# A change to a kernel

A Trainium2 kernel in Tile. Each change is traced through the code before it is run; then its result is given, and at the end why.

## The inputs

From the reference program:

~~~python
D_MODEL = 1024
BATCH = 1
SEQ = 256
DEPTH = 1
MOBA_HEADS = 8
MOBA_HEAD_DIM = 64
MOBA_WIDTH = MOBA_HEADS * MOBA_HEAD_DIM
MOBA_ROT_DIM = MOBA_HEAD_DIM // 4
MOBA_BLOCK = 256
MOBA_TOPK = 3
MOBA_Q_CHUNK = 128
MLA_HEADS = 8
MLA_NOPE = 64
MLA_ROPE = 32
MLA_V = 64
MLA_Q_LORA = 384
MLA_KV_LORA = 256
MLA_WIDTH = MLA_HEADS * MLA_V
MLA_Q_BLOCK = 128
ROPE_THETA = 500000.0
D_FF = 4 * D_MODEL
EPS = 1e-6
IN_WIDTH = 3 * MOBA_WIDTH + MLA_Q_LORA + MLA_KV_LORA + MLA_ROPE + 2 * D_MODEL
D_MIX = D_MODEL
D_A = D_MIX // 2
D_B = D_MIX - D_A
A_GROUPS = 8
A_GROUP_DIM = D_A // A_GROUPS
CHUNK = 128
B_HEADS = 8
HEAD_DIM = D_B // B_HEADS
DILATED_BRANCHES = ((128, 1), (512, 4), (2048, 16))
ROPE_THETA_2 = 10000.0
D_IN = 2 * D_A + 3 * D_B
N_KEYS = 128
N_EXPERTS = N_KEYS * N_KEYS
PEER_HEADS = 8
PEER_TOPK = 16
D_KEY = 256
PEER_TOKEN_BLOCK = 128
_drawn_inputs = setup_inputs
def setup_inputs(seed=0):
    out = dict(first_inputs(seed))
    for name, value in second_inputs(seed + 1).items():
        if name != "x":
            out[name + "_2"] = value
    return out
def setup_inputs(seed=0):
    import zlib
    import numpy as np
    out = dict(_drawn_inputs(seed))
    spreads = {}
    factors = {'b_gate': 8.0,
     'norm1_g_2': 3.334,
     'ln_v_g_2': 18.437,
     'ln_v_b_2': 17.411,
     'b_spatial_2': 18.636,
     'out_norm_a_g_2': 20.526,
     'out_norm_b_g_2': 18.256,
     'norm2_g_2': 14.881,
     'final_norm_g_2': 8.361}
    for name, (base, spread) in spreads.items():
        noise = np.random.default_rng([zlib.crc32(name.encode()), seed]).standard_normal(out[name].shape)
        drawn = base * np.exp(spread * noise) if base else spread * noise
        out[name] = __import__('jax').numpy.asarray(drawn.astype(out[name].dtype))
    for name, factor in factors.items():
        out[name] = (out[name] * factor).astype(out[name].dtype)
    return out
~~~

## The kernel

This version passes the check below. Parts that the changes do not touch are left out, as marked.

~~~python
from contextlib import ExitStack
import numpy as np
import concourse.bass as bass
import concourse.tile as tile
from concourse import mybir
from concourse._compat import with_exitstack
F32 = mybir.dt.float32
F32R = mybir.dt.float32r
I32 = mybir.dt.int32
U32 = mybir.dt.uint32
AF = mybir.ActivationFunctionType
OP = mybir.AluOpType
AX = mybir.AxisListType
PSUM = bass.MemoryType.PSUM
DRAM = bass.MemoryType.DRAM
P = 128
S = 256
TB = 2
D = 1024
KB = 8
EPS = 1e-6
NEG = -1.0e30
LOW = -3.0e38
NE = 16384
# ... lines 25 to 31 stand in the diff
C_R2 = C_DIL + 512
C_FREQ = C_R2 + 128
C_I50 = C_FREQ + 24
C_TOK = C_I50 + 50
C_N = C_TOK + 2
STAIR = [(0, 0, 1, 16), (16, 1, 1, 8), (24, 2, 1, 5), (29, 3, 1, 4), (33, 4, 1, 3), (36, 5, 3, 2), (42, 8, 8, 1)]
NCAND = 50
W1_BLOCKS = [(1536, 384), (1920, 288), (0, 512), (512, 512), (1024, 512)]
def constants():
    c = np.zeros((P, C_N), np.float32)
    q = np.arange(P)[:, None]
    k = np.arange(P)[None, :]
    c[:, C_CAUS + 128:C_CAUS + 256] = np.where(k <= q, 0.0, NEG)
    for tb in range(TB):
        i = tb * P + np.arange(P)[:, None]
# ... lines 47 to 50 left out
    for tb in range(TB):
# ... lines 52 to 59 left out
    c[:, C_TOK + 1] = P + np.arange(P)
    return c
@with_exitstack
def block_kernel(ctx: ExitStack, tc: tile.TileContext, a, out, dbg=None):
    nc = tc.nc
    vec, act, pe, pool = nc.vector, nc.scalar, nc.tensor, nc.gpsimd
    const = ctx.enter_context(tc.tile_pool(name="const", bufs=1))
    ring = ctx.enter_context(tc.tile_pool(name="ring", bufs=1))
    small = ctx.enter_context(tc.tile_pool(name="small", bufs=4))
    hp = ctx.enter_context(tc.tile_pool(name="hp", bufs=1))
    ps = ctx.enter_context(tc.tile_pool(name="ps", bufs=1, space=PSUM))
    dram = ctx.enter_context(tc.tile_pool(name="dram", bufs=1, space=DRAM))
    xres = dram.tile([P, TB, D], F32, name="xres")
    gd = dram.tile([NE * S, 1], F32, name="gd")
    def dump(name, t):
        if dbg and name in dbg:
# ... lines 76 to 96 stand in the diff
        return got
# ... lines 98 to 104 stand in the diff
        if line[0]:
# ... lines 106 to 111 stand in the diff
        matmul(p, xl, yh, False, last)
    def split(p, h, l):
        act.activation(h, p, AF.Copy)
        vec.tensor_tensor(l, p, h.bitcast(F32), op=OP.subtract)
    def acc(shape):
        return ps.tile(shape, F32, name="acc", bufs=4)
    def mid(shape):
        return ps.tile(shape, F32, name="mid", bufs=2)
    def tps(shape):
        return ps.tile(shape, F32, name="tps", bufs=2)
    def rsqrt(s0, s1=0.0):
        x, x2, y, t, z = (small.tile([P, 1], F32, name=f"rs_{n}") for n in ("x", "x2", "y", "t", "z"))
        c = 0.375 * 0.375
        vec.tensor_scalar(x, s0, EPS, s1, op0=OP.add, op1=OP.add)
        vec.tensor_scalar(y.bitcast(I32), x.bitcast(I32), -0.5, float(0x5F3759DF), op0=OP.mult, op1=OP.add)
        vec.tensor_scalar(t, y, x, y, op0=OP.mult, op1=OP.mult)
        vec.tensor_scalar(t, t, -10.0 / 3.0, t, op0=OP.add, op1=OP.mult)
        vec.tensor_scalar(y, t, 5.0, y, op0=OP.add, op1=OP.mult)
        vec.tensor_scalar(x2, x, c, None, op0=OP.mult)
        vec.tensor_scalar(t, y, x2, y, op0=OP.mult, op1=OP.mult)
        vec.tensor_scalar(z, y, c, None, op0=OP.mult)
        vec.tensor_scalar(t, t, -10.0 / 3.0, t, op0=OP.add, op1=OP.mult)
        vec.tensor_scalar(z, t, 5.0, z, op0=OP.add, op1=OP.mult)
        return z
    def rstd(srcs, junk, n):
        s = small.tile([P, 2], F32, name="ssq")
        for i, src in enumerate(srcs):
            act.activation(junk[:, i * 512:i * 512 + src.shape[1]], src, AF.Square, scale=float(n) ** -0.5,
                           accum_out=s[:, i:i + 1])
        return rsqrt(s[:, 0:1], s[:, 1:2] if len(srcs) > 1 else 0.0)
    def parts(pl=hp):
        return (pl.tile([P, TB, KB, P], F32R, name="hh"), pl.tile([P, TB, KB, P], F32R, name="hl"))
    def gain_row(pl, name, n, tag="gain"):
        g = pl.tile([P, n], F32, name=tag, bufs=2 if tag == "gain" else 1)
        ap = a[name]
        act.dma_start(out=g[:, :n], in_=bass.AP(tensor=ap.tensor, offset=ap.offset, ap=[[0, P], [1, n]]))
        return g[:, :n]
    def transpose_split(src, nk, dsth, dstl):
        for k0 in range(0, nk, 4):
# ... lines 151 to 165 stand in the diff
        for b in range(2):
            c = slice(b * 512, (b + 1) * 512)
            vec.scalar_tensor_tensor(y[:, c], pp[b], r, gain[:, c], op0=OP.mult, op1=OP.mult)
            vec.tensor_tensor(x[:, c], x[:, c], y[:, c], op=OP.add)
    def project(xh, xl, nk, blocks):
        for _ in projecting(xh, xl, nk, blocks):
            pass
    def projecting(xh, xl, nk, blocks, step=1):
        got = []
        for name, u0, units, w, emit in blocks:
            ws = []
            for n, pieces in enumerate(units):
                for (h, l), c in zip(weights(name, u0 + n, pieces), pieces):
                    ws += [(h[:, j:j + w], l[:, j:j + w]) for j in range(0, c, w)]
            got.append((ws, w, emit))
        for tb in range(TB):
            for ws, w, emit in got:
                p = acc([P, 512])
# ... lines 184 to 189 stand in the diff
    def rows_product(xh, xl, name, done):
        ws = [w for u in range(4) for w in weights(name, u)]
        for tb in range(TB):
            pp = [acc([P, 512]) for b in range(2)]
            for k in range(KB):
# ... lines 195 to 200 stand in the diff
            pass
    def stations(name, u, xh, xl, tile_, done):
        w = weights(name, u)
        p = tile_([P, 2, S])
        for n in range(2):
            for k in range(KB):
# ... lines 207 to 212 stand in the diff
    def rope(dst, src, cos, sin, nh, half, wk):
        c = cos.unsqueeze(1).to_broadcast([P, nh, half])
        s = sin.unsqueeze(1).to_broadcast([P, nh, half])
        x1, x2 = src[:, :, :half], src[:, :, half:]
        for d, y1, y2, op in ((dst[:, :, :half], x1, x2, OP.subtract), (dst[:, :, half:], x2, x1, OP.add)):
            t = wk.tile([P, 2, 8, 32], F32, name="rope_t", bufs=2)
            ta, tb_ = t[:, 0, :nh, :half], t[:, 1, :nh, :half]
            vec.tensor_tensor(ta, y1, c, op=OP.mult)
            vec.tensor_tensor(tb_, y2, s, op=OP.mult)
            vec.tensor_tensor(d, ta, tb_, op=op)
    def attention(wk, heads, masks, causal, filler):
        keys = [P if causal and tb == 0 else S for tb in range(TB)]
        cols = [slice(tb * keys[0], tb * keys[0] + keys[tb]) for tb in range(TB)]
        blocks = [(0, 0), (0, 1), (1, 1)] if causal else [(0, 0), (0, 1), (1, 0), (1, 1)]
        sm, po = {}, {}
        def scores_(i):
            q, k, v, scale, done = heads[i]
# ... lines 230 to 232 left out
            r = small.tile([P, TB], F32, name="at_r")
            for tb in range(TB):
                matmul(p[:, cols[tb]], q[:, tb, :], k[:, :keys[tb] // P, :], True, True)
            for tb in range(TB):
                vec.tensor_tensor_reduce(s[:, cols[tb]], p[:, cols[tb]], masks[tb], 1.0, LOW, op0=OP.add, op1=OP.max,
                                         accum_out=m[:, tb:tb + 1])
            vec.tensor_scalar(m, m, -scale, None, op0=OP.mult)
            for tb in range(TB):
                act.activation(s[:, cols[tb]], s[:, cols[tb]], AF.Exp, bias=m[:, tb:tb + 1], scale=scale,
                               accum_out=r[:, tb:tb + 1])
            vec.reciprocal(r, r)
            for tb in range(TB):
                vec.tensor_scalar(s[:, cols[tb]], s[:, cols[tb]], r[:, tb:tb + 1], None, op0=OP.mult)
        def turned(i):
            s = sm[i]
# ... lines 248 to 254 stand in the diff
            q, k, v, scale, done = heads[i]
            if i % 2 == 0:
                po[0] = acc([P, S])
            o, st = po[0][64 * (i % 2):64 * (i % 2) + 64], sm.pop(i)
            matmul(o, v(0), st[:, 0:2, :], True, False)
            if causal:
                matmul(o[:, P:], v(1), st[:, 2, :], False, True)
            else:
# ... lines 263 to 269 stand in the diff
            next(filler, None)
            turned(i)
            if i + 2 < len(heads):
# ... lines 273 to 288 stand in the diff
        c = float(np.sqrt(2.0 / np.pi))
        y = wk.tile([P, 512], F32, name="at_s", bufs=3)
        x = wk.tile([P, 4, P], F32, name="at_t", bufs=2).rearrange("p a b -> p (a b)")
        act.activation(y, p, AF.Square)
        act.activation(x, p, AF.Copy)
        vec.tensor_scalar(y, y, 0.044715, 1.0, op0=OP.mult, op1=OP.add)
        vec.tensor_tensor(y, y, x, op=OP.mult)
        act.activation(y, y, AF.Tanh, scale=c)
        vec.tensor_scalar(y, y, 0.5, 0.5, op0=OP.mult, op1=OP.add)
        vec.tensor_tensor(dst, y, x, op=OP.mult)
    p1 = ExitStack()
    xp = p1.enter_context(tc.tile_pool(name="xp", bufs=1))
    x = [xp.tile([P, D], F32, name=f"x{tb}") for tb in range(TB)]
    nc.sync.dma_start(out=x[0], in_=a["x"][0])
    g_pre = gain_row(xp, "g_pre_mix", D)
    ident = const.tile([P, P], F32, name="ident")
    act.dma_start(out=ident, in_=a["ident"])
    nc.sync.dma_start(out=x[1], in_=a["x"][1])
    b1 = ExitStack()
    wk = b1.enter_context(tc.tile_pool(name="wk1", bufs=1))
    b1b = ExitStack()
# ... lines 310 to 316 stand in the diff
    act.dma_start(out=tok, in_=a["consts"][:, C_I50:])
    post = const.tile([P, TB], I32, name="post")
    act.dma_start(out=post, in_=a["positions"])
    bgate = const.tile([P, 16], F32, name="bgate")
    act.dma_start(out=bgate, in_=a["b_gate"])
    gq = gain_row(wk, "g_q_norm", 384, tag="gq")
    gkv = gain_row(wk, "g_kv_norm", 256, tag="gkv")
    cqh = wkb.tile([P, TB, 4, P], F32R, name="oah")
    cql = wkb.tile([P, TB, 4, P], F32R, name="oal")
    ckh = wkb.tile([P, TB, 4, P], F32R, name="obh")
    ckl = wkb.tile([P, TB, 4, P], F32R, name="obl")
    krr = [wk.tile([P, 1, 32], F32, name=f"krr{tb}") for tb in range(TB)]
    qaT = wk.tile([P, TB, 4, P], F32, name="qaT")
    kaT = wk.tile([P, TB, 4, P], F32, name="kaT")
    va = wk.tile([P, TB, 512], F32, name="va")
    qbT = wk.tile([P, TB, 8, P], F32, name="qbT")
    kbT = wk.tile([P, TB, 8, P], F32, name="kbT")
    vb = wk.tile([P, TB, 512], F32, name="vb")
    def cnat(p):
        c = wk.tile([P, 512], F32, name="cnat", bufs=2)
        if p is not None:
            act.activation(c[:, :p.shape[1]], p, AF.Copy)
# ... lines 339 to 349 stand in the diff
            rope(c.rearrange("p (h d) -> p h d", h=8)[:, :, :16], p.rearrange("p (h d) -> p h d", h=8)[:, :, :16],
                 rcos[:, tb, 0:8], rsin[:, tb, 0:8], 8, 8, wk)
            heads_T(c, 4, P, dst[:, tb])
        return emit
    def emit_va(tb, p):
        act.activation(va[:, tb, :], p, AF.Copy)
    def emit_uq(b):
        def emit(tb, p):
            c = cnat(p)
            rope(c[:, :384].rearrange("p (h d) -> p h d", h=4)[:, :, 64:],
                 p.rearrange("p (h d) -> p h d", h=4)[:, :, 64:], rcos[:, tb, 8:24], rsin[:, tb, 8:24], 4, 16, wk)
            heads_T(c[:, :384], 4, 96, qbT[:, tb, 4 * b:4 * b + 4, :])
        return emit
    def emit_ukv(b):
        def emit(tb, p):
# ... lines 365 to 367 left out
            act.activation(cv[:, :, :64], pv[:, :, :64], AF.Copy)
# ... lines 369 to 372 left out
    whole = [(1024, 1024)] * 2
    project(hh, hl, KB, [(f"w_in_n{W1_BLOCKS[0][0]}", 0, [(768, 768)] * 2, 384, emit_cq)])
# ... lines 375 to 382 left out
    for tb in range(TB):
        vec.tensor_scalar(ang[:, tb, :], cst[:, C_FREQ:C_FREQ + 24], posf[:, tb:tb + 1], None, op0=OP.mult)
    vec.tensor_scalar(trn, ang, float(1.0 / (2.0 * np.pi)), 12582912.0, op0=OP.mult, op1=OP.add)
    vec.tensor_scalar(trn, trn, -12582912.0, None, op0=OP.add)
    rest = 2.0 * np.pi
    for bits in (8, 9, 9, 24):
# ... lines 389 to 391 left out
        vec.scalar_tensor_tensor(ang, trn, -c, ang, op0=OP.mult, op1=OP.add)
# ... lines 393 to 395 left out
    act.activation(rcos, ang, AF.Sin, scale=-1.0, bias=hpi)
    vec.tensor_scalar(bgate, bgate, 0.5, None, op0=OP.mult)
    project(hh, hl, KB, [(f"w_in_n{W1_BLOCKS[1][0]}", 0, [(576, 576)] * 2, 288, emit_ckv)])
    for b, emit in ((2, emit_rot(qaT)), (3, emit_rot(kaT)), (4, emit_va)):
        project(hh, hl, KB, [(f"w_in_n{W1_BLOCKS[b][0]}", 0, whole, 512, emit)])
    for b in range(2):
        project(ckh, ckl, 2, [("w_ukv", b, [(1024,)], 512, emit_ukv(b))])
        project(cqh, cql, 3, [("w_uq", b, [(768, 384)], 384, emit_uq(b))])
# ... lines 404 to 408 left out
    gates = wkb.tile([P, 16, S], F32, name="gates")
    def out_parts(oh, ol):
        def done(n, p):
            split(p.rearrange("p (b t) -> p b t", b=TB), oh[:, :, n, :], ol[:, :, n, :])
        return done
    def gate_done(u, p):
        for n in range(2):
            act.activation(gates[:, 2 * u + n, :], p[:, n, :], AF.Tanh, scale=0.5, bias=bgate[:, 2 * u + n:2 * u + n + 1])
    def gating():
        for u in range(8):
            yield from stations("w_gate", u, hh, hl, acc, gate_done)
    def whole_head(t):
        return lambda h: t[:96, :, h, :]
    attention(wk, [head(pair(qaT), pair(kaT), va, h, 0.125, out_parts(oah, oal)) for h in range(8)]
              + [head(whole_head(qbT), whole_head(kbT), vb, h, 96.0 ** -0.5, out_parts(obh, obl)) for h in range(8)],
              caus, True, gating())
    b1.close()
    b1 = ExitStack()
    extra.append(b1.enter_context(tc.tile_pool(name="wkx", bufs=1, reuse_waits="tile")))
    mh, ml = parts()
    for u in range(4):
        ws = weights("w_branch", u)
        for n in range(2):
            n8 = 2 * u + n
            pp = [mid([P, S]), mid([P, S])]
            for p, oh, ol, base in ((pp[0], oah, oal, 0), (pp[1], obh, obl, 4)):
                for k in range(4):
                    h, l = (w[:, (base + k) * P:(base + k + 1) * P] for w in ws[n])
                    mm3(p, h, l, oh[:, :, k, :], ol[:, :, k, :], k == 0, k == 3)
            ma = wkb.tile([P, S], F32, name="ma", bufs=2)
            mb = wkb.tile([P, S], F32, name="mb", bufs=2)
            vec.scalar_tensor_tensor(ma, gates[:, n8, :], 1.0, pp[0], op0=OP.add, op1=OP.mult)
            vec.scalar_tensor_tensor(mb, gates[:, 8 + n8, :], 1.0, pp[1], op0=OP.add, op1=OP.mult)
            vec.tensor_tensor(ma, ma, mb, op=OP.add)
            mv = ma.rearrange("p (b t) -> p b t", b=TB)
            act.activation(mh[:, :, n8, :], mv, AF.Copy, scale=0.5)
            vec.scalar_tensor_tensor(ml[:, :, n8, :], mv, 0.5, mh[:, :, n8, :].bitcast(F32), op0=OP.mult, op1=OP.subtract)
    b1b.close()
    b1b = ExitStack()
    wk = b1b.enter_context(tc.tile_pool(name="wkm", bufs=1, side="right", reuse_waits="tile"))
    hh, hl = parts(wk)
    gpm = gain_row(wk, "g_post_mix", D)
# ... lines 451 to 457 stand in the diff
    gpo = gain_row(xp, "g_post_mlp", D)
    g_n1 = gain_row(xp, "norm1_g", D)
    NZ = 32
    gz = gd.rearrange("(n p f) o -> n p (f o)", p=P, n=NZ)
    zero = wk.tile([P, NE * S // (P * NZ)], F32, name="zero")
    vec.memset(zero, 0.0)
    def zeros(n0, n1):
        for n in range(n0, n1):
            after(last_raw[0], nc.sync.dma_start(out=gz[n], in_=zero))
    mf = {}
    def up_done(u, p):
        r = wk.tile([P, 2, S], F32, name="mr", bufs=2)
        act.activation(r, p, AF.Relu)
        vec.tensor_tensor(r, r, r, op=OP.mult)
        mf[u] = (wk.tile([P, 2, S], F32R, name="mfh", bufs=5), wk.tile([P, 2, S], F32R, name="mfl", bufs=5))
        split(r, *mf[u])
    def down(us, pp, done=None):
        ws = {u: weights("w_down", u) for u in us}
        for tt in ([[0], [1]] if len(us) > 1 else [[0, 1]]):
            for u in us:
                for n in range(2):
                    for tb in tt:
                        t = slice(tb * P, (tb + 1) * P)
                        for b in range(2):
# ... lines 482 to 493 stand in the diff
            t = slice(tb * P, (tb + 1) * P)
# ... lines 495 to 505 stand in the diff
    LAST = 4
    for u in range(16):
        if u >= 3 and u + 1 < 16:
            station("w_up", u - 3, hh, hl, mid, lambda v, p: up_done(v + 4, p))
        zeros(2 * u, 2 * u + 2)
        if pp is None:
            pp = [[acc([P, 512]) for b in range(2)] for tb in range(TB)]
        if u < 16 - LAST:
            down([u], pp)
    down(range(16 - LAST, 16), pp, mlp_done)
    dump("x2", x)
    extra.pop()
    b1b.close()
    hh, hl = hn, hnl
    b2 = ExitStack()
    wk = b2.enter_context(tc.tile_pool(name="wk2", bufs=1, side="right", reuse_waits="tile"))
    qT = wk.tile([P, TB, 4, P], F32, name="qT")
    kT = wk.tile([P, TB, 4, P], F32, name="kT")
    vd = wk.tile([P, TB, 512], F32, name="vd")
    ua = wk.tile([P, TB, 512], F32, name="ua")
    vn = wk.tile([P, TB, 512], F32, name="vn")
    wsp = wk.tile([P, 8, P], F32, name="wsp")
    act.dma_start(out=wsp, in_=a["w_spatial"])
    bsp = const.tile([P, 8], F32, name="bsp")
    act.dma_start(out=bsp, in_=a["b_spatial"])
    skey = const.tile([P, 2, P], F32, name="skey")
    act.dma_start(out=skey, in_=a["sub_keys"])
    lng = gain_row(wk, "ln_v_g", 512, tag="lng")
    lnb = gain_row(wk, "ln_v_b", 512, tag="lnb")
    ong = gain_row(wk, "out_norm_g", 512, tag="ong")
    ong_t = wk.tile([P, 4], F32, name="ong_t")
    act.dma_start(out=ong_t, in_=a["out_norm_gt"])
    ones2 = wk.tile([P, 2], F32, name="ones2")
    vec.memset(ones2, 1.0)
    gn2 = gain_row(xp, "norm2_g", D)
    def emit_rot2(dst):
        def emit(tb, p):
# ... lines 543 to 546 left out
            heads_T(c, 4, P, dst[:, tb])
        return emit
    def emit_vd(tb, p):
        act.activation(vd[:, tb, :], p, AF.Copy)
    def emit_ua(tb, p):
        gelu(ua[:, tb, :], p, wk)
    def emit_v(tb, p):
# ... lines 554 to 559 left out
        r = rsqrt(mv[:, 1:2])
        vec.tensor_scalar(c, c, mv[:, 0:1], r, op0=OP.subtract, op1=OP.mult)
        vec.tensor_tensor(c, c, lng, op=OP.mult)
        vec.tensor_tensor(vn[:, tb, :], c, lnb, op=OP.add)
    mxh, mxl = parts(wk)
    xnh, xnl = parts()
    project(hh, hl, KB, [("w_in_2", 4, whole, 512, emit_rot2(qT)), ("w_in_2", 6, whole, 512, emit_rot2(kT))])
    project(hh, hl, KB, [("w_in_2", 8, whole, 512, emit_vd)])
    ssq = wk.tile([P, 2, TB], F32, name="mix_ssq")
    sq = wk.tile([P, 4, S], F32, name="mix_sq")
    def dilated(n, p):
        act.activation(sq[:, n, :], p, AF.Square)
        pv = p.rearrange("p (b t) -> p b t", b=TB)
        h, l = mxh[:, :, 4 + n, :], mxl[:, :, 4 + n, :]
        act.activation(h, pv, AF.Copy, scale=ong_t[:, n:n + 1])
        vec.scalar_tensor_tensor(l, pv, ong_t[:, n:n + 1], h.bitcast(F32), op0=OP.mult, op1=OP.subtract)
    def gated():
        for u, emit in ((2, emit_v), (0, emit_ua)):
# ... lines 578 to 616 stand in the diff
    b1.close()
    p1.close()
    pk = ctx.enter_context(tc.tile_pool(name="pk", bufs=1, reuse_waits="tile"))
    pqs = ExitStack()
    pq = pqs.enter_context(tc.tile_pool(name="pq", bufs=1, side="right", reuse_waits="tile"))
    scattered = []
    HG = 2
    turns = [None]
    def turn_of(i):
        if turns[0] is not None:
            after(turns[0], i)
    def best16(vals, idx, src, n, first=False):
        w = pq.tile([P, P], F32, name="tk_w", bufs=2)
        i = vec.max(vals[:, 0:8], src)
        if first:
            turn_of(i)
        vec.max_index(idx[:, 0:8], vals[:, 0:8], src)
# ... lines 634 to 644 stand in the diff
    def rank(h, tb):
        if (h // HG, tb) not in halves:
            halves[h // HG, tb] = (pq.tile([P, HG, 2, 16], F32, name=f"hv{h // HG}{tb}"),
                                   pq.tile([P, HG, 2, 16], U32, name=f"hi{h // HG}{tb}"))
        hv, hi = halves[h // HG, tb]
        s = ranked.pop((h, tb))
# ... lines 651 to 673 stand in the diff
        turn_of(vec.tensor_scalar(hf[:, :, 0, :], hi[:, :, 0, :], 128.0, None, op0=OP.mult))
        turn_of(vec.tensor_copy(hf[:, :, 1, :], hi[:, :, 1, :]))
        cand = pq.tile([P, HG, NCAND], F32, name="cand")
        ecand = pq.tile([P, HG, NCAND], F32, name="ecand")
        for dst, src in ((cand, hv), (ecand, hf)):
            for o, i0, r, c in STAIR:
                turn_of(vec.tensor_tensor(dst[:, :, o:o + r * c].rearrange("p h (r c) -> p h r c", c=c),
                                          src[:, :, 0, i0:i0 + r].unsqueeze(3).to_broadcast([P, HG, r, c]),
                                          src[:, :, 1, 0:c].unsqueeze(2).to_broadcast([P, HG, r, c]), op=OP.add))
            yield
        sc = pq.tile([P, HG, 16], F32, name="sc16")
        pos = pq.tile([P, HG, 16], U32, name="pos")
        posf = pq.tile([P, HG, 16], F32, name="posf")
        ef = pq.tile([P, HG, 16], F32, name="ef")
        i50 = tok[:, :NCAND]
        for h in range(HG):
            best16(sc[:, h, :], pos[:, h, :], cand[:, h, :], NCAND)
            yield
        vec.tensor_copy(posf, pos)
        for h in range(HG):
            for k in range(16):
                junk = pq.tile([P, NCAND], F32, name="ejunk", bufs=3)
                vec.scalar_tensor_tensor(junk, i50, posf[:, h, k:k + 1], ecand[:, h, :], op0=OP.is_equal,
                                         op1=OP.mult, accum_out=ef[:, h, k:k + 1])
                if k % 8 == 7:
                    yield
        lin = pq.tile([P, HG, 16], U32, name="lin", bufs=8)
        turns[0] = vec.tensor_scalar(lin, ef, float(S), tok[:, NCAND + tb:NCAND + tb + 1], op0=OP.mult, op1=OP.add)
        gw = pq.tile([P, HG, 16], F32, name="gw", bufs=8)
        vec.tensor_tensor(gw, sc, sc[:, :, 0:1].to_broadcast([P, HG, 16]), op=OP.subtract)
        act.activation(gw, gw, AF.Exp)
        gs = pq.tile([P, HG], F32, name="gs")
        vec.tensor_reduce(gs, gw, axis=AX.X, op=OP.add)
        vec.reciprocal(gs, gs)
        vec.tensor_tensor(gw, gw, gs.unsqueeze(2).to_broadcast([P, HG, 16]), op=OP.mult)
        halves[g, tb] = (lin, gw)
        yield
    waiting = [[]]
    def scatter(h, tb):
        if waiting:
            waiting[0].append((h, tb))
            return
        lin, gw = halves[h // HG, tb]
        for k in range(16):
            d = pool.indirect_dma_start(
                out=gd, out_offset=bass.IndirectOffsetOnAxis(ap=lin[:, h % HG, k:k + 1], axis=0),
                in_=gw[:, h % HG, k:k + 1], in_offset=None, compute_op=OP.add)
            for other, o in scattered:
                if other == (h, tb) or other[1] != tb:
                    tc.declare_no_dep(d.ins, o.ins, reason="other rows of the table")
            after(pool_split[0], d)
            scattered.append(((h, tb), d))
# ... lines 726 to 734 stand in the diff
                if tb:
                    scatter(g * HG + 1, 0)
                    scatter(g * HG + 1, 1)
                for h, t in list(ranked)[:2]:
                    rank(h, t)
# ... lines 740 to 754 stand in the diff
        scatter(h, tb)
    helpers[0] = [vec]
    acts = {}
    def u_done(u, p):
        acts[u] = pk.tile([P, 2, S], F32, name="acts", bufs=NACT)
        act.activation(acts[u], p, AF.Gelu_apprx_tanh)
    def u_unit(u):
        station("expert_u", u, xnh, xnl, mid, u_done)
    NU = NCHUNK // 2
    for u in range(NACT):
        u_unit(u)
        for _ in range(2):
            next(later, None)
    for _ in later:
        pass
    pqs.close()
    pv = ctx.enter_context(tc.tile_pool(name="pv", bufs=1, reuse_waits="tile"))
    gtab = {}
    po = [[acc([P, 512]) for b in range(2)] for tb in range(TB)]
    def v_units(us, done=None):
        ws, wt = {}, {}
        for u in us:
# ... lines 777 to 780 left out
            w = acts.pop(u)
            d = vec.tensor_tensor(w, w, gtab[u // 2][:, 2 * (u % 2):2 * (u % 2) + 2, :], op=OP.mult)
            after(last_split[0], d)
            wt[u] = (pv.tile([P, 2, S], F32R, name="ah", bufs=2), pv.tile([P, 2, S], F32R, name="al", bufs=2))
            split(w, *wt[u])
            ws[u] = weights("expert_v", u)
        for tt in ([[0], [1]] if len(us) > 1 else [[0, 1]]):
            for u in us:
                for n in range(2):
                    for tb in tt:
                        t = slice(tb * P, (tb + 1) * P)
                        for b in range(2):
                            c = slice(b * 512, (b + 1) * 512)
                            mm3(po[tb][b], wt[u][0][:, n, t], wt[u][1][:, n, t], ws[u][n][0][:, c], ws[u][n][1][:, c],
                                u + n == 0, u == NU - 1 and n == 1)
            if done:
                done(tt[0])
    fin = []
    def finish(tb):
        if not fin:
            y = hp.tile([P, TB, D], F32, name="hh")
            z = hp.tile([P, TB, D], F32, name="hl")
            pool.dma_start(out=y, in_=xres)
            ap = a["final_norm_g"]
            pool.dma_start(out=z[:, 1, :], in_=bass.AP(tensor=ap.tensor, offset=ap.offset, ap=[[0, P], [1, D]]))
            fin.extend([y, z])
        y, z, gfin = fin[0][:, tb, :], fin[1][:, 0, :], fin[1][:, 1, :]
        for b in range(2):
            c = slice(b * 512, (b + 1) * 512)
            vec.tensor_tensor(y[:, c], y[:, c], po[tb][b], op=OP.add)
        r = rstd([y[:, :512], y[:, 512:]], z, D)
        for b in range(2):
            c = slice(b * 512, (b + 1) * 512)
# ... lines 814 to 820 left out
def _cols(w, blocks, group):
# ... lines 822 to 824 left out
    for n0, n in blocks:
        for g in range(0, k, group):
            us.append(r[g:g + group, :, n0:n0 + n].transpose(1, 0, 2).reshape(P, group * n))
# ... lines 828 to 834 left out
def layout(i):
    i = {k: np.asarray(v) for k, v in i.items()}
    a = {"consts": constants(), "ident": np.eye(P, dtype=np.float32)}
    a["x"] = i["x"].reshape(TB, P, D)
# ... lines 839 to 861 left out
    a["w_out_2"] = _rows(i["w_out_2"][0])
    a["w_query_n"] = _cols(i["w_query_2"][0], [(0, 512), (512, 512)], 4)
    a["w_query"] = _station(i["w_query_2"][0][:, 1024:])
    u = i["expert_u_2"][0].reshape(NCHUNK // 2, 2, P, KB, P)
# ... lines 866 to 868 left out
def kernel(**inputs):
# ... lines 870 to 876 left out
    out = nc.dram_tensor("out_0_dram", (S, D), F32, kind="ExternalOutput").ap()
# ... lines 878 to 880 left out
    return r.results[0]["out_0_dram"].reshape(1, S, D)
~~~

## The check

Each version is built for the chip and then run in the instruction-level simulator with its race detector on. The run must end, and the outputs must be finite and agree with the reference within bounds. A version can fail by a data race, a semaphore race, a deadlock, NaN or inf, wrong values, a read of memory that it has not written, or a refusal by the build. The simulator fills memory that was never written with NaN and refuses most reads of bytes that still belong to an earlier tile. Tile gives a tile its slot at its first write; tiles of one tag take their slots in the order in which the code first writes them, while other ready work may be reordered; a deadlock over slots is found when the kernel is built.

## Change 1, to the kernel above

~~~diff
--- before.py
+++ after.py
@@ -25,7 +25,7 @@
 NCHUNK = NE // P
 NACT = 52
 NSC = 8
-QSTEPS = (11, 13, 6)
+QSTEPS = (13, 6)
 UCOLS = 2048
 C_CAUS = 0
 C_DIL = C_CAUS + 256
@@ -76,21 +76,21 @@
             for tb in range(TB):
                 act.dma_start(out=dbg[name][:, tb, :], in_=t[tb])
     extra, last_raw, last_split = [], [None], [None]
-    turn = [0, 0]
+    count = [0, 0]
     helpers = [[vec, vec, pool]]
     def weights(name, u, pieces=(1024, 1024)):
         raw = ring.tile([P, UCOLS], F32, name="raw", bufs=3)
         last_raw[0] = nc.sync.dma_start(out=raw[:, :sum(pieces)], in_=a[name][u])
-        turn[0] += 1
-        pl = (extra + [ring])[turn[0] % (1 + len(extra))]
+        count[0] += 1
+        pl = (extra + [ring])[count[0] % (1 + len(extra))]
         got, c0 = [], 0
         for n in pieces:
             b = 2 if extra[1:] and pl is extra[1] else 4
             h = pl.tile([P, 1024], F32R, name="wh", bufs=b)
             l = pl.tile([P, 1024], F32R, name="wl", bufs=b)
             act.activation(h[:, :n], raw[:, c0:c0 + n], AF.Copy)
-            turn[1] += 1
-            eng = helpers[0][turn[1] % len(helpers[0])]
+            count[1] += 1
+            eng = helpers[0][count[1] % len(helpers[0])]
             last_split[0] = eng.tensor_tensor(l[:, :n], raw[:, c0:c0 + n], h[:, :n].bitcast(F32), op=OP.subtract)
             got.append((h, l))
             c0 += n
@@ -98,7 +98,8 @@
     def after(first, second):
         tc.add_manual_dep(second.ins, first.ins.name, mybir.DependencyInfo(
             mybir.DependencyClass.NoSync, mybir.DependencyReason.DATA), reason="issue order")
-    line = [False, None]
+    line = [True, None]
+    late = []
     def matmul(p, x, y, start, stop):
         in_line(pe.matmul(p, x, y, start=start, stop=stop))
     def in_line(i):
@@ -106,6 +107,20 @@
             if line[1] is not None:
                 after(line[1], i)
             line[1] = i
+    def turn(out, src):
+        in_line(pe.transpose(out, src, ident))
+    def defer(n, f):
+        late.append([n, f])
+    def tick(n=1):
+        for e in late:
+            e[0] -= n
+        due = [e for e in late if e[0] <= 0]
+        late[:] = [e for e in late if e[0] > 0]
+        for e in reversed(due):
+            e[1]()
+    def settle():
+        while late:
+            tick(100)
     def mm3(p, xh, xl, yh, yl, first, last):
         matmul(p, xh, yh, first, False)
         matmul(p, xh, yl, False, False)
@@ -151,15 +166,15 @@
             n = min(4, nk - k0)
             p = tps([P, 4, P])
             for k in range(n):
-                pe.transpose(p[:, k, :], src[:, (k0 + k) * P:(k0 + k + 1) * P], ident)
+                turn(p[:, k, :], src[:, (k0 + k) * P:(k0 + k + 1) * P])
             split(p[:, :n, :], dsth[:, k0:k0 + n, :], dstl[:, k0:k0 + n, :])
-    def norm_parts(wk, src, n, gain, dsth, dstl):
+    def norm_parts(wk, src, n, gain, dsth, dstl, wait):
         y = wk.tile([P, D], F32, name="ny", bufs=2)
         r = rstd([src[:, c:min(c + 512, n)] for c in range(0, n, 512)], y, n)
         for c in range(0, n, 512):
             e = min(c + 512, n)
             vec.scalar_tensor_tensor(y[:, c:e], src[:, c:e], r, gain[:, c:e], op0=OP.mult, op1=OP.mult)
-            transpose_split(y[:, c:e], (e - c) // P, dsth[:, c // P:e // P, :], dstl[:, c // P:e // P, :])
+        defer(wait, lambda: transpose_split(y[:, :n], n // P, dsth, dstl))
     def residual(wk, x, pp, gain):
         y = wk.tile([P, D], F32, name="ny", bufs=2)
         r = rstd(pp, y, D)
@@ -184,6 +199,7 @@
                 for k in range(nk):
                     mm3(p[:, :w], xh[:, tb, k, :], xl[:, tb, k, :], *ws[k], k == 0, k == nk - 1)
                     if k == nk - 1:
+                        tick()
                         emit(tb, p[:, :w])
                     if k % step == step - 1:
                         yield
@@ -195,6 +211,7 @@
                 for b in range(2):
                     c = slice(b * 512, (b + 1) * 512)
                     mm3(pp[b], xh[:, tb, k, :], xl[:, tb, k, :], ws[k][0][:, c], ws[k][1][:, c], k == 0, k == KB - 1)
+            tick()
             done(tb, pp)
     def station(*args):
         for _ in stations(*args):
@@ -207,6 +224,7 @@
                 h, l = (y[:, k * P:(k + 1) * P] for y in w[n])
                 mm3(p[:, n, :], h, l, xh[:, :, k, :], xl[:, :, k, :], k == 0, k == KB - 1)
                 if n == 1 and k == KB - 1:
+                    tick()
                     done(u, p)
                 if k % 4 == 3:
                     yield
@@ -248,7 +266,7 @@
             t = tps([P, 4, P])
             for n, (kt, tb) in enumerate(blocks):
                 c = cols[tb].start + kt * P
-                in_line(pe.transpose(t[:, n, :], s[:, c:c + P], ident))
+                turn(t[:, n, :], s[:, c:c + P])
             sm[i] = wk.tile([P, 4, P], F32, name="at_t", bufs=2)
             act.activation(sm[i][:, :len(blocks), :], t[:, :len(blocks), :], AF.Copy)
         def values(i):
@@ -263,7 +281,7 @@
                 matmul(o, v(1), st[:, 2:4, :], False, True)
             if i % 2:
                 done(po[0])
-        line[:] = [True, None]
+        settle()
         scores_(0)
         scores_(1)
         for i in range(len(heads)):
@@ -273,16 +291,17 @@
                 scores_(i + 2)
             next(filler, None)
             values(i)
-        line[0] = False
         for _ in filler:
             pass
     def head(qT, kT, v, h, scale, done):
         return (qT(h), kT(h), lambda kt: v[:, kt, h * 64:(h + 1) * 64], scale, lambda p: done(h // 2, p))
     def heads_T(src, nblk, width, dst):
-        p = tps([P, 4, P])
-        for b in range(nblk):
-            pe.transpose(p[:width, b, :], src[:, b * width:(b + 1) * width], ident)
-        act.activation(dst[:width], p[:width, :nblk, :], AF.Copy)
+        def f():
+            p = tps([P, 4, P])
+            for b in range(nblk):
+                turn(p[:width, b, :], src[:, b * width:(b + 1) * width])
+            act.activation(dst[:width], p[:width, :nblk, :], AF.Copy)
+        defer(1, f)
     def pair(t):
         return lambda h: t[64 * (h % 2):64 * (h % 2) + 64, :, h // 2, :]
     def gelu(dst, p, wk):
@@ -310,7 +329,8 @@
     wkb = b1b.enter_context(tc.tile_pool(name="wk1b", bufs=1, side="right"))
     hh, hl = parts()
     for tb in range(TB):
-        norm_parts(wk, x[tb], D, g_pre, hh[:, tb], hl[:, tb])
+        norm_parts(wk, x[tb], D, g_pre, hh[:, tb], hl[:, tb], 1 + tb)
+    tick()
     cst = xp.tile([P, C_I50], F32, name="cst")
     act.dma_start(out=cst, in_=a["consts"][:, :C_I50])
     tok = const.tile([P, C_N - C_I50], F32, name="tok")
@@ -339,11 +359,11 @@
         return c
     def emit_cq(tb, p):
         c = cnat(p)
-        norm_parts(wk, c[:, :384], 384, gq, cqh[:, tb], cql[:, tb])
+        norm_parts(wk, c[:, :384], 384, gq, cqh[:, tb], cql[:, tb], 2)
     def emit_ckv(tb, p):
         c = cnat(p)
         rope(krr[tb], c[:, 256:288].rearrange("p (h d) -> p h d", h=1), rcos[:, tb, 8:24], rsin[:, tb, 8:24], 1, 16, wk)
-        norm_parts(wk, c[:, :256], 256, gkv, ckh[:, tb], ckl[:, tb])
+        norm_parts(wk, c[:, :256], 256, gkv, ckh[:, tb], ckl[:, tb], 2)
     def emit_rot(dst):
         def emit(tb, p):
             c = cnat(p)
@@ -451,7 +471,7 @@
     gpr = gain_row(wk, "g_pre_mlp", D)
     def mixed(tb, pp):
         residual(wk, x[tb], pp, gpm)
-        norm_parts(wk, x[tb], D, gpr, hh[:, tb], hl[:, tb])
+        norm_parts(wk, x[tb], D, gpr, hh[:, tb], hl[:, tb], 1 + tb)
     rows_product(mh, ml, "w_out", mixed)
     extra.append(wk)
     dump("x1", x)
@@ -482,12 +502,13 @@
                             c = slice(b * 512, (b + 1) * 512)
                             mm3(pp[tb][b], mf[u][0][:, n, t], mf[u][1][:, n, t], ws[u][n][0][:, c], ws[u][n][1][:, c],
                                 u + n == 0, u == 15 and n == 1)
+            tick()
             if done:
                 done(tt[0], pp[tt[0]])
     hn, hnl = parts()
     def mlp_done(tb, pp):
         residual(wk, x[tb], pp, gpo)
-        norm_parts(wk, x[tb], D, g_n1, hn[:, tb], hnl[:, tb])
+        norm_parts(wk, x[tb], D, g_n1, hn[:, tb], hnl[:, tb], 1 + tb)
     def up_first(b):
         mf[2 * b], mf[2 * b + 1] = ([wk.tile([P, 2, S], F32R, name=n, bufs=5) for n in ("mfh", "mfl")] for _ in range(2))
         def emit(tb, p):
@@ -495,11 +516,13 @@
             r = wk.tile([P, 2, S], F32, name="mr", bufs=2).rearrange("p a b -> p (a b)")
             act.activation(r, p, AF.Relu)
             vec.tensor_tensor(r, r, r, op=OP.mult)
-            q = tps([P, 4, P])
-            for k in range(4):
-                pe.transpose(q[:, k, :], r[:, k * P:(k + 1) * P], ident)
-            for n in range(2):
-                split(q[:, 2 * n:2 * n + 2, :], mf[2 * b + n][0][:, :, t], mf[2 * b + n][1][:, :, t])
+            def f():
+                q = tps([P, 4, P])
+                for k in range(4):
+                    turn(q[:, k, :], r[:, k * P:(k + 1) * P])
+                for n in range(2):
+                    split(q[:, 2 * n:2 * n + 2, :], mf[2 * b + n][0][:, :, t], mf[2 * b + n][1][:, :, t])
+            defer(1, f)
         return emit
     project(hh, hl, KB, [("w_up_n", 2 * b, whole, 512, up_first(b)) for b in range(2)])
     pp = None
@@ -578,39 +601,41 @@
             yield from projecting(hh, hl, KB, [("w_in_2", u, whole, 512, emit)], 2)
     attention(wk, [head(pair(qT), pair(kT), vd, h, 0.125, dilated) for h in range(8)],
               [cst[:, C_DIL + tb * S:C_DIL + (tb + 1) * S] for tb in range(TB)], False, gated())
+    ws = [w for u in range(4) for w in weights("w_out_2", u)]
+    ys = []
     for tb in range(TB):
         p = acc([P, 8, 64])
         for gi in range(8):
-            pe.matmul(p[:, gi, :], wsp[:, gi, :], vn[:, tb, gi * 64:(gi + 1) * 64], start=True, stop=True)
+            matmul(p[:, gi, :], wsp[:, gi, :], vn[:, tb, gi * 64:(gi + 1) * 64], True, True)
         o = wk.tile([P, 512], F32, name="onat", bufs=2)
         vec.tensor_tensor(o.rearrange("p (g c) -> p g c", g=8), p, bsp.unsqueeze(2).to_broadcast([P, 8, 64]), op=OP.add)
         vec.tensor_tensor(o, o, ua[:, tb, :], op=OP.mult)
-        y = wk.tile([P, D], F32, name="ny", bufs=2)[:, :512]
-        act.activation(y, o, AF.Square, scale=512.0 ** -0.5, accum_out=ssq[:, 0, tb:tb + 1])
-        y = wk.tile([P, D], F32, name="ny", bufs=2)[:, :512]
-        vec.tensor_tensor(y, o, ong, op=OP.mult)
-        transpose_split(y, 4, mxh[:, tb, 0:4, :], mxl[:, tb, 0:4, :])
-    def mixer_tail():
-        p = tps([P, TB, 2])
-        for tb in range(TB):
-            for n in range(4):
-                pe.matmul(p[:, tb, :], sq[:, n, tb * P:(tb + 1) * P], ones2, start=n == 0, stop=n == 3)
-        vec.tensor_scalar(ssq[:, 1, :], p[:, :, 0], 1.0 / 512.0, None, op0=OP.mult)
-        ra = [rsqrt(ssq[:, 0, tb:tb + 1]) for tb in range(TB)]
-        rb = [rsqrt(ssq[:, 1, tb:tb + 1]) for tb in range(TB)]
-        ws = [w for u in range(4) for w in weights("w_out_2", u)]
-        for tb in range(TB):
-            for b in range(2):
-                c = slice(b * 512, (b + 1) * 512)
-                for first, r in ((4, rb), (0, ra)):
-                    p = acc([P, 512])
-                    for k in range(first, first + 4):
-                        mm3(p, mxh[:, tb, k, :], mxl[:, tb, k, :], ws[k][0][:, c], ws[k][1][:, c], k == first,
-                            k == first + 3)
-                    vec.scalar_tensor_tensor(x[tb][:, c], p, r[tb], x[tb][:, c], op0=OP.mult, op1=OP.add)
-            act.dma_start(out=xres[:, tb, :], in_=x[tb])
-            norm_parts(wk, x[tb], D, gn2, xnh[:, tb], xnl[:, tb])
-    mixer_tail()
+        y = wk.tile([P, D], F32, name="ny", bufs=2)
+        act.activation(y[:, 512:], o, AF.Square, scale=512.0 ** -0.5, accum_out=ssq[:, 0, tb:tb + 1])
+        vec.tensor_tensor(y[:, :512], o, ong, op=OP.mult)
+        ys.append(y)
+    p = tps([P, TB, 2])
+    for tb in range(TB):
+        for n in range(4):
+            matmul(p[:, tb, :], sq[:, n, tb * P:(tb + 1) * P], ones2, n == 0, n == 3)
+    vec.tensor_scalar(ssq[:, 1, :], p[:, :, 0], 1.0 / 512.0, None, op0=OP.mult)
+    rb = [rsqrt(ssq[:, 1, tb:tb + 1]) for tb in range(TB)]
+    ra = [rsqrt(ssq[:, 0, tb:tb + 1]) for tb in range(TB)]
+    def mixed_half(tb, first, r):
+        for b in range(2):
+            c = slice(b * 512, (b + 1) * 512)
+            p = acc([P, 512])
+            for k in range(first, first + 4):
+                mm3(p, mxh[:, tb, k, :], mxl[:, tb, k, :], ws[k][0][:, c], ws[k][1][:, c], k == first, k == first + 3)
+            vec.scalar_tensor_tensor(x[tb][:, c], p, r[tb], x[tb][:, c], op0=OP.mult, op1=OP.add)
+    for tb in range(TB):
+        mixed_half(tb, 4, rb)
+        transpose_split(ys[tb][:, :512], 4, mxh[:, tb, 0:4, :], mxl[:, tb, 0:4, :])
+    for tb in range(TB):
+        mixed_half(tb, 0, ra)
+        tick()
+        act.dma_start(out=xres[:, tb, :], in_=x[tb])
+        norm_parts(wk, x[tb], D, gn2, xnh[:, tb], xnl[:, tb], 1 + tb)
     dump("x3", x)
     extra.clear()
     b2.close()
@@ -634,11 +659,11 @@
         vec.match_replace(w[:, :n], vals[:, 0:8], src, LOW)
         vec.max(vals[:, 8:16], w[:, :n])
         return vec.max_index(idx[:, 8:16], vals[:, 8:16], w[:, :n])
-    halves, ranked = {}, {}
+    halves, ranked, done = {}, {}, set()
     def scores(h, tb, q):
         p = tps([P, 2, P])
         for n in range(2):
-            pe.matmul(p[:, n, :], q[:, n, :], skey[:, n, :], start=True, stop=True)
+            matmul(p[:, n, :], q[:, n, :], skey[:, n, :], True, True)
         s = pq.tile([P, 2, P], F32, name="sc", bufs=NSC)
         act.activation(s, p, AF.Copy)
         ranked[h, tb] = s
@@ -651,23 +676,24 @@
         for n in range(2):
             i = best16(hv[:, h % HG, n, :], hi[:, h % HG, n, :], s[:, n, :], P, True)
         turns[0] = i
+        done.add((h, tb))
     def query_first(b):
         def emit(tb, p):
             y = pq.tile([P, 512], F32, name="qn", bufs=1)
             act.activation(y, p, AF.Copy)
-            t = tps([P, 4, P])
-            for k in range(4):
-                pe.transpose(t[:, k, :], y[:, k * P:(k + 1) * P], ident)
-            q = pq.tile([P, 4, P], F32, name="q", bufs=2)
-            act.activation(q, t, AF.Copy)
-            for n in range(2):
-                scores(2 * b + n, tb, q[:, 2 * n:2 * n + 2, :])
+            def f():
+                t = tps([P, 4, P])
+                for k in range(4):
+                    turn(t[:, k, :], y[:, k * P:(k + 1) * P])
+                q = pq.tile([P, 4, P], F32, name="q", bufs=2)
+                act.activation(q, t, AF.Copy)
+                defer(1, lambda: [scores(2 * b + n, tb, q[:, 2 * n:2 * n + 2, :]) for n in range(2)])
+            defer(1, f)
         return emit
     def query_done(u, p):
         q = pq.tile([P, 2, S], F32, name="q", bufs=2)
         act.activation(q, p, AF.Copy)
-        for tb in range(TB):
-            scores(u + 4, tb, q[:, :, tb * P:(tb + 1) * P])
+        defer(1, lambda: [scores(u + 4, tb, q[:, :, tb * P:(tb + 1) * P]) for tb in range(TB)])
     def pairs(g, tb):
         hv, hi = halves[g, tb]
         hf = pq.tile([P, HG, 2, 16], F32, name="hf")
@@ -726,9 +752,11 @@
     def routing():
         for g in range(4):
             for tb in range(TB):
-                for h in range(HG):
-                    if (g * HG + h, tb) in ranked:
-                        rank(g * HG + h, tb)
+                for h in range(g * HG, (g + 1) * HG):
+                    while h < 8 and (h, tb) not in ranked and (h, tb) not in done:
+                        yield
+                    if (h, tb) in ranked:
+                        rank(h, tb)
                         yield
                 yield from pairs(g, tb)
                 scatter(g * HG, tb)
@@ -740,15 +768,12 @@
                     yield
     helpers[0] = [pool]
     later = routing()
-    project(xnh, xnl, KB, [("w_query_n", 0, whole, 512, query_first(0))])
+    project(xnh, xnl, KB, [("w_query_n", 2 * b, whole, 512, query_first(b)) for b in range(2)])
     for _ in range(QSTEPS[0]):
-        next(later)
-    project(xnh, xnl, KB, [("w_query_n", 2, whole, 512, query_first(1))])
-    for _ in range(QSTEPS[1]):
         next(later)
     for u in range(4):
         station("w_query", u, xnh, xnl, mid, query_done)
-        for _ in range(QSTEPS[2]):
+        for _ in range(QSTEPS[1]):
             next(later)
     pool_split = last_split[:]
     for h, tb in waiting.pop():
~~~

### Trace

1. Hunks in order.
 - `QSTEPS` loses an entry, becoming `(13, 6)`.
 - `turn` the counter becomes `count`; tags `raw` (3), `wh`, `wl` (4 or 2) are unchanged.
 - `line` starts as `[True, None]`; `late`, `turn`, `defer`, `tick`, `settle` are new.
 - `norm_parts` defers its transposes by `wait` ticks, holding an `ny` tile (2 slots).
 - `projecting`, `rows_product`, `stations` and `down` call `tick()`.
 - `attention` settles first; its transposes use `turn`.
 - `heads_T` and `up_first` defer, holding a source tile and `mr`.
 - The mixer tail is reordered: `w_out_2` weights move ahead, `ys` keeps two `ny`, and matmuls join the line.
 - `scores`, `query_first`, `query_done` are deferred or put in line; `done` is a new set.
 - `routing` yields while a head is not ranked.
 - The two `w_query_n` projections become one call with two blocks.

2. Names. Does a stale `turn` counter survive? `count[0]` and `count[1]` cover all its uses in `weights`, and `turn` is now the transpose helper. The set `done` in the outer function meets only parameters and locals of the same name in the other helpers. The lambdas capture `y`, `n`, `dsth` of one call each, so no late binding across loop trips.

3. First norms. `norm_parts(..., 1 + tb)` leaves counts 1 and 2, and `tick()` runs tb 0, leaving tb 1 at 1. The `emit_cq` projection reads `hh[:, 0]`, then at k = 7 `tick()` writes `hh[:, 1]` before the tb 1 matmuls. `emit_cq(0)` takes the third `ny`, whose slot belonged to x0, already transposed. cq0 runs at the ckv tb 0 tick, cq1 at tb 1; ckv0 and ckv1 run in the qaT projection. `ckh` is therefore complete before `w_ukv`. Each `heads_T` runs at the next tick, before the next emit takes another `cnat`. Lines 365 to 372 are left out, so the tiles of `emit_ukv` are only partly visible. `settle()` empties the rest before `scores_(0)`.

4. `mixed` and `up_first`. `rows_product` ticks before `done`: tb 0 runs at the tb 1 tick, and tb 1 keeps count 2. The up projection has two blocks, hence two ticks in tb 0, so `hh[:, 1]` is written before its tb 1 matmuls. This two-block form holds 4 units, 8 `wh` pieces; the pools then are wkx (4), wkm (2) and ring (4), and the rotation of units is as before. The slots were enough there.

5. `mlp_done`. tb 1 leaves count 2 with its `ny` in wkm, then `b1b.close()` runs and `wk2` opens on the same side. Does the late read of `ny` meet new owners of its bytes? In `project` of `w_in_2`, `emit_rot2(qT)` for tb 0 comes first, and its `heads_T` is deferred to the second tick. There `for e in reversed(due)` runs the head transposes before the older norm transposes. If the head's source overlays `ny`, the source waits for the norm transposes, while the line puts those after the head transposes: a cycle. Addresses cannot be summed from the printed lines, so this stays possible. After `b2.close()`, the x3 norm for tb 1 has the same exposure to `pq`.

6. Mixer. `ws` takes 4 units of `w_out_2`, 8 pieces, with `extra` holding wkx after `extra.pop()`: 2 pools times 4 slots, alternating, so exactly full. Rows of `mxh` 4 to 7 come from `dilated`, rows 0 to 3 from `transpose_split(ys[tb]...)` before `mixed_half(tb, 0, ra)`. The two `ny` are read before the third is written. The Square writes `y[:, 512:]` and the product `y[:, :512]`, so they are disjoint.

7. Query projection: `project(xnh, xnl, KB, [("w_query_n", 2 * b, whole, 512, query_first(b)) for b in range(2)])`. How many slots exist? `extra.clear()` has run, and every line from there to this call is printed, none appending. So `(extra + [ring])[count[0] % 1]` is ring, and `b` is 4.
 Demand: `whole` is 2 units of 2 pieces, so block 0 writes wh #1 to #4 and block 1 writes #5 to #8, likewise `wl`. `projecting` builds both blocks before any matmul:
 - #1 to #4 take slots 0 to 3.
 - #5 wants slot 0, which waits for every reader of #1.
 - #1's readers are block 0 at tb 0 and block 0 at tb 1, since the loop is `for tb in range(TB): for ws, w, emit in got:`.

8. Can the scheduler reorder around it? `matmul` passes through `in_line`, and `line[0]` is True throughout, so `after(line[1], i)` ties each matmul to the previous one. The order is b0/tb0, b1/tb0, b0/tb1, b1/tb1. b1/tb0 needs #5; #5 needs b0/tb1 finished; b0/tb1 follows b1/tb0 in the line. That is a closed cycle with no timing in it. The `pq` and `hp` pools give no more `wh` slots, as `weights` never uses them. The older code made two calls, with 4 pieces each, so block 0's slots were free before block 1's next use was demanded.

9. Remaining places. `routing` yields until a head is ranked; later ticks in `u_unit` stations run the last `query_done`, so the final drain ends. Nested `defer` in `query_first` appends after `late[:]` was rebuilt, so it is not lost. `scores` p is [P, 2, P] fp32, 1 KiB, inside a 2 KiB bank. Fp32 transposes and matmuls keep their old operands.

10. Weighing. Step 8 is certain on any schedule and is met when slots are assigned, before simulation. Step 5 is possible and would most likely show as the same kind of cycle. The forecast is a slot deadlock in the build, on tags `wh`/`wl` of ring at the merged query projection.

Verdict before the run: it deadlocks (chance of passing: 4 in 100).

### Result

The version deadlocked.

~~~text
DeadlockException: Deadlock detected!
Tile gain_4098 (needed by I-4099, InstDMACopy from kernel.py::162) is waiting for a slot of tag 'gain' (without tag= or offset=, a tile's tag is its name) of pool 'xp' (bufs=2); all of that tag's slots are held by gain_2381, gain_2383.
Tile wh_2429 (needed by I-2431, InstActivation from kernel.py::91) is waiting for a slot of tag 'wh' (without tag= or offset=, a tile's tag is its name) of pool 'wkm' (bufs=2); all of that tag's slots are held by wh_2399, wh_2403.
Tile raw_2779 (needed by I-2780, InstDMACopy from kernel.py::83) is waiting for a slot of tag 'raw' (without tag= or offset=, a tile's tag is its name) of pool 'ring' (bufs=3); all of that tag's slots are held by raw_2427, raw_2677, raw_2711.
Tile wh_2713 (needed by I-2715, InstActivation from kernel.py::91) is waiting for a slot of tag 'wh' (without tag= or offset=, a tile's tag is its name) of pool 'ring' (bufs=4); all of that tag's slots are held by wh_2409, wh_2413, wh_2598, wh_2602.
If the tiles on a line above must be live at the same time, raise bufs= for their tag or give some of them another tag.
  line 903, in kernel: with tile.TileContext(nc, schedule_with_timeline_sim=True) as tc:
~~~

## Trying a fix

The root is the second line: in `wkm`, `wh_2429` waits for `wh_2399` and `wh_2403`. The `w_up_n` projection builds four two-piece units before a matmul, rotating over `wkx`, `wkm` and `ring`. The numbers put unit 1 in `wkm`, unit 2 in `ring` (`wh_2409`, `wh_2413`), unit 4 in `wkm` again, where two slots hold one unit. `line = [True, None]` now puts block 1 at tb 0, which needs unit 4, before block 0 at tb 1, unit 1's last reader. The `gain`, `raw` and ring lines queue behind that. Step 4 called these slots enough. Unit 4 needs another pool: advancing `count[0]` once starts the four in `ring` and keeps the merged form. Steps 7 and 8 hold for `w_query_n`: ring alone cannot take eight pieces, so two calls. Step 5's late `ny` reads are settled before their pools close.

~~~diff
--- before.py
+++ after.py
@@ -475,4 +475,5 @@
     rows_product(mh, ml, "w_out", mixed)
     extra.append(wk)
+    count[0] += 1
     dump("x1", x)
     gpo = gain_row(xp, "g_post_mlp", D)
@@ -537,4 +538,5 @@
             down([u], pp)
     down(range(16 - LAST, 16), pp, mlp_done)
+    settle()
     dump("x2", x)
     extra.pop()
@@ -637,4 +639,5 @@
         act.dma_start(out=xres[:, tb, :], in_=x[tb])
         norm_parts(wk, x[tb], D, gn2, xnh[:, tb], xnl[:, tb], 1 + tb)
+    settle()
     dump("x3", x)
     extra.clear()
@@ -769,5 +772,6 @@
     helpers[0] = [pool]
     later = routing()
-    project(xnh, xnl, KB, [("w_query_n", 2 * b, whole, 512, query_first(b)) for b in range(2)])
+    for b in range(2):
+        project(xnh, xnl, KB, [("w_query_n", 2 * b, whole, 512, query_first(b))])
     for _ in range(QSTEPS[0]):
         next(later)
~~~

The up units fall in ring, wkx, wkm, ring. The last four `w_down` units come 28 later and fall in wkx, wkm, ring, wkx, so neither group doubles wkm. Each query call needs four ring slots, and `settle()` writes `xnh[:, 1]` before the first call reads it. No tile is added. The risks are a second fault hidden behind the first, in the sixteen score tiles or the final expert units, whose calls are left out. Chance of passing: 77 in 100.

The patched version passed the check.

The run confirms that the build now orders and the simulated outputs agree; the patched version was not run on a chip. The patch cures the fault, and the `w_up_n` projection stays merged. It gives up the merged `w_query_n` call and, at two `settle()` calls, the norm's overlap with the next projection. None of the four hunks was tested alone. `count[0] += 1` fixes only the phase: another odd `weights` call could bring the cycle back.

## Why change 1 failed

The rule comes from the code and the message: a slot returns only after its tile's last use, so tiles that a fixed matmul order keeps live together must fit the slots of their own tag in their own pool.

Before the change `line[0]` was False at this projection. Block 0 at tb 1 could then overtake block 1 at tb 0 and free the slots that the last unit waits for.

On a chip. The build stops while the instructions are being ordered, so no program exists and nothing reaches a chip.

The trace in hindsight. The forecast of a slot deadlock was right. Steps 7 and 8 found the mechanism, a forced matmul line against slot reuse, but step 10 placed it "at the merged query projection", and the build stopped at `w_up_n`.

Step 4 is false: "The slots were enough there". Its own wkm (2) meets two of the four units, so 4 pieces need 4 slots where wkm has 2.

The query cycle also follows from the code (8 pieces, 4 ring slots), but no run tested it alone; the patched version avoids it by making two calls.

Step 5 was a guess about addresses and stays unsettled; the patched version settles before both closes. Step 3 rested partly on left-out lines.

To carry over. When a change forces all matmuls into code order, recount wherever weights are read in more than one pass (a projection over both `tb`, `down` over several units), per pool in the rotation, the weight pieces needed before the first piece's last reader against the `bufs` of their tag in that pool, not against the sum of slots.
